# MoE phase: expert pass order, background generator steps, pool order of the extra weight buffers, and the final norm's mean step

A Trainium2 kernel in Tile, reviewed for correctness before it was run.

## The reference

~~~python
import jax, jax.numpy as jnp
from jax import lax
import numpy as np
D_MODEL = 1024
BATCH = 1
SEQ = 256
DEPTH = 2
HGRN_HEADS = 4
HGRN_HEAD_DIM = 128
HGRN_WIDTH = HGRN_HEADS * HGRN_HEAD_DIM
HGRN_CHUNK = 64
SB_HEADS = 8
SB_HEAD_DIM = 64
SB_WIDTH = SB_HEADS * SB_HEAD_DIM
SB_BLOCK = 128
FFN_DIM = 3584
N_EXPERTS = 8
TOP_K = 2
RMS_EPS = 1e-6
IN_WIDTH = 4 * HGRN_WIDTH + 3 * SB_WIDTH + 2 * D_MODEL
kernel_name = 'hybrid_hgrn2_stickbreak_moe'
def _split_points():
    sizes = [HGRN_WIDTH] * 4 + [SB_WIDTH] * 3 + [D_MODEL] * 2
    pts, acc = [], 0
    for s in sizes[:-1]:
        acc += s
        pts.append(acc)
    return pts
def rms_norm(x, g):
    x32 = x.astype(jnp.float32)
    y = x32 * lax.rsqrt(jnp.mean(x32 * x32, axis=-1, keepdims=True) + RMS_EPS)
    return (y * g.astype(jnp.float32)).astype(x.dtype)
def hgrn2_chunkwise(q, k, v, log_f):
    B, S, H, Dk = q.shape
    Dv = v.shape[-1]
    n = S // HGRN_CHUNK
    def to_chunks(t):
        return t.reshape(B, n, HGRN_CHUNK, H, t.shape[-1]).transpose(1, 0, 3, 2, 4)
    causal = jnp.tril(jnp.ones((HGRN_CHUNK, HGRN_CHUNK), dtype=bool))[:, :, None]
    def step(s_prev, inp):
        qb, kb, vb, fb = inp
        b = jnp.cumsum(fb, axis=2)
        diff = b[:, :, :, None, :] - b[:, :, None, :, :]
        decay = jnp.exp(jnp.where(causal, diff, -jnp.inf))
        scores = jnp.einsum('bhtd,bhtsd,bhsd->bhts', qb, decay, kb)
        o = (jnp.einsum('bhts,bhsv->bhtv', scores, vb)
             + jnp.einsum('bhtd,bhdv->bhtv', qb * jnp.exp(b), s_prev))
        b_last = b[:, :, -1:, :]
        s_new = (jnp.exp(b_last[:, :, 0, :])[..., None] * s_prev
                 + jnp.einsum('bhsd,bhsv->bhdv', kb * jnp.exp(b_last - b), vb))
        return s_new, o
    s0 = jnp.zeros((B, H, Dk, Dv), jnp.float32)
    _, o = lax.scan(step, s0, (to_chunks(q), to_chunks(k), to_chunks(v), to_chunks(log_f)))
    return o.transpose(1, 0, 3, 2, 4).reshape(B, S, H, Dv)
def stick_breaking_attention(q, k, v):
    B, S, H, d = q.shape
    scale = d ** -0.5
    outs = []
    for blk in range(S // SB_BLOCK):
        t0 = blk * SB_BLOCK
        kl = t0 + SB_BLOCK
        z = jnp.einsum('bthd,bshd->bhts', q[:, t0:kl], k[:, :kl]).astype(jnp.float32) * scale
        t_idx = t0 + jnp.arange(SB_BLOCK)[:, None]
        s_idx = jnp.arange(kl)[None, :]
        strict = s_idx < t_idx
        log_keep = jnp.where(strict, jax.nn.log_sigmoid(-z), 0.0)
        after = lax.cumsum(log_keep, axis=3, reverse=True) - log_keep
        w = jnp.where(strict, jnp.exp(jax.nn.log_sigmoid(z) + after), 0.0)
        outs.append(jnp.einsum('bhts,bshd->bthd', w, v[:, :kl].astype(jnp.float32)))
    return jnp.concatenate(outs, axis=1)
def hybrid_mixer(h, w_in, lb, out_norm, w_branch_a, w_branch_b, w_out):
    B, S, _ = h.shape
    proj = jnp.einsum('bsd,dn->bsn', h, w_in)
    hq, hf, hi, hog, sq, sk, sv, ga, gb = jnp.split(proj, _split_points(), axis=-1)
    def hh(t):
        return t.reshape(B, S, HGRN_HEADS, HGRN_HEAD_DIM).astype(jnp.float32)
    lb = lb.reshape(HGRN_HEADS, HGRN_HEAD_DIM)
    zf = hh(hf)
    log_f = jnp.logaddexp(jnp.log(lb), jnp.log1p(-lb) + jax.nn.log_sigmoid(zf))
    k_in = (1.0 - lb) * jax.nn.sigmoid(-zf)
    o_a = hgrn2_chunkwise(jax.nn.silu(hh(hq)), k_in, hh(hi), log_f)
    o_a = rms_norm(o_a, out_norm) * jax.nn.silu(hh(hog))
    o_a = o_a.reshape(B, S, HGRN_WIDTH).astype(h.dtype)
    def sh(t):
        return t.reshape(B, S, SB_HEADS, SB_HEAD_DIM)
    o_b = stick_breaking_attention(sh(sq), sh(sk), sh(sv)).reshape(B, S, SB_WIDTH).astype(h.dtype)
    y = (jax.nn.sigmoid(ga) * jnp.einsum('bsn,nd->bsd', o_a, w_branch_a)
         + jax.nn.sigmoid(gb) * jnp.einsum('bsn,nd->bsd', o_b, w_branch_b))
    return jnp.einsum('bsd,de->bse', y, w_out)
def swiglu(h, w_gate, w_up, w_down):
    a = jnp.einsum('...d,df->...f', h, w_gate)
    u = jnp.einsum('...d,df->...f', h, w_up)
    return jnp.einsum('...f,fd->...d', jax.nn.silu(a) * u, w_down)
def moe_swiglu(h, w_router, w_gate, w_up, w_down):
    B, S, D = h.shape
    t = h.reshape(B * S, D)
    logits = jnp.einsum('td,de->te', t, w_router).astype(jnp.float32)
    top_val, top_idx = lax.top_k(logits, TOP_K)
    top_w = jax.nn.softmax(top_val, axis=-1)
    combine = jnp.einsum('tk,tke->te', top_w, jax.nn.one_hot(top_idx, N_EXPERTS, dtype=jnp.float32))
    y = jnp.zeros((B * S, D), jnp.float32)
    for e in range(N_EXPERTS):
        y = y + combine[:, e:e + 1] * swiglu(t, w_gate[e], w_up[e], w_down[e]).astype(jnp.float32)
    return y.astype(h.dtype).reshape(B, S, D)
def setup_inputs(seed: int = 0) -> dict:
    key = jax.random.key(seed)
    ks = jax.random.split(key, 20)
    f32 = jnp.float32
    n_dense = (DEPTH + 1) // 2
    n_moe = DEPTH // 2
    res = (2 * DEPTH) ** -0.5
    def nrm(k, shape, fan_in, extra=1.0):
        return jax.random.normal(k, shape, f32) * (fan_in ** -0.5) * extra
    def gain(k, shape):
        return 1.0 + 0.02 * jax.random.normal(k, shape, f32)
    return {
        'x': jax.random.normal(ks[0], (BATCH, SEQ, D_MODEL), f32),
        'mix_norm': gain(ks[1], (DEPTH, D_MODEL)),
        'w_in': nrm(ks[2], (DEPTH, D_MODEL, IN_WIDTH), D_MODEL),
        'hgrn_lb_logits': 0.5 * jax.random.normal(ks[3], (DEPTH, HGRN_WIDTH), f32),
        'hgrn_out_norm': gain(ks[4], (DEPTH, HGRN_HEAD_DIM)),
        'w_branch_hgrn': nrm(ks[5], (DEPTH, HGRN_WIDTH, D_MODEL), HGRN_WIDTH),
        'w_branch_sb': nrm(ks[6], (DEPTH, SB_WIDTH, D_MODEL), SB_WIDTH),
        'w_out': nrm(ks[7], (DEPTH, D_MODEL, D_MODEL), D_MODEL, res),
        'ffn_norm': gain(ks[8], (DEPTH, D_MODEL)),
        'dense_w_gate': nrm(ks[9], (n_dense, D_MODEL, FFN_DIM), D_MODEL),
        'dense_w_up': nrm(ks[10], (n_dense, D_MODEL, FFN_DIM), D_MODEL),
        'dense_w_down': nrm(ks[11], (n_dense, FFN_DIM, D_MODEL), FFN_DIM, res),
        'moe_router': nrm(ks[12], (n_moe, D_MODEL, N_EXPERTS), D_MODEL),
        'moe_w_gate': nrm(ks[13], (n_moe, N_EXPERTS, D_MODEL, FFN_DIM), D_MODEL),
        'moe_w_up': nrm(ks[14], (n_moe, N_EXPERTS, D_MODEL, FFN_DIM), D_MODEL),
        'moe_w_down': nrm(ks[15], (n_moe, N_EXPERTS, FFN_DIM, D_MODEL), FFN_DIM, res),
        'final_norm': gain(ks[16], (D_MODEL,)),
    }
def reference(x, mix_norm, w_in, hgrn_lb_logits, hgrn_out_norm, w_branch_hgrn, w_branch_sb, w_out,
              ffn_norm, dense_w_gate, dense_w_up, dense_w_down, moe_router, moe_w_gate, moe_w_up,
              moe_w_down, final_norm):
    lb_all = jnp.cumsum(jax.nn.softmax(hgrn_lb_logits.astype(jnp.float32), axis=0), axis=0)
    lb_all = lb_all - lb_all[0:1]
    for layer in range(DEPTH):
        h = rms_norm(x, mix_norm[layer])
        x = x + hybrid_mixer(h, w_in[layer], lb_all[layer], hgrn_out_norm[layer],
                             w_branch_hgrn[layer], w_branch_sb[layer], w_out[layer])
        h = rms_norm(x, ffn_norm[layer])
        j = layer // 2
        if layer % 2 == 0:
            x = x + swiglu(h, dense_w_gate[j], dense_w_up[j], dense_w_down[j])
        else:
            x = x + moe_swiglu(h, moe_router[j], moe_w_gate[j], moe_w_up[j], moe_w_down[j])
    return rms_norm(x, final_norm)
_drawn_inputs = setup_inputs
def setup_inputs(seed=0):
    import zlib
    import numpy as np
    out = dict(_drawn_inputs(seed))
    spreads = {}
    factors = {'mix_norm': 2.672,
     'hgrn_lb_logits': 4.711,
     'hgrn_out_norm': 4.9,
     'final_norm': 8.161,
     'ffn_norm': 7.346}
    for name, (base, spread) in spreads.items():
        noise = np.random.default_rng([zlib.crc32(name.encode()), seed]).standard_normal(out[name].shape)
        drawn = base * np.exp(spread * noise) if base else spread * noise
        out[name] = __import__('jax').numpy.asarray(drawn.astype(out[name].dtype))
    for name, factor in factors.items():
        out[name] = (out[name] * factor).astype(out[name].dtype)
    return out
~~~

## The kernel before

This version passed the check below.

Parts that the change does not touch are left out, as marked.

~~~python
from contextlib import ExitStack
import concourse.bass as bass
import concourse.tile as tile
from concourse import mybir
from concourse._compat import with_exitstack
from concourse.masks import make_identity
F32 = mybir.dt.float32
F32R = mybir.dt.float32r
U32 = mybir.dt.uint32
U8 = mybir.dt.uint8
I32 = mybir.dt.int32
AF = mybir.ActivationFunctionType
ALU = mybir.AluOpType
P = 128
T = 256
NTB = 2
D = 1024
KB = 8
HH = 4
FFN = 3584
NFC = 7
NE = 8
EPS = 1e-6
RAW = 3
EXTRA = 6
LEAD = 2
CAPS = (96, 64) * 4
B4 = 12
@with_exitstack
def hybrid_trunk(ctx, tc, x, mix_norm, w_in, lb_logits, out_norm, w_br_a, w_br_b, w_out, ffn_norm,
# ... lines 31 to 33 left out
    const = ctx.enter_context(tc.tile_pool(name="const", bufs=1))
    rawp = ctx.enter_context(tc.tile_pool(name="rawp", bufs=RAW))
    big = ctx.enter_context(tc.tile_pool(name="big", bufs=3))
    small = ctx.enter_context(tc.tile_pool(name="small", bufs=2))
    psp = ctx.enter_context(tc.tile_pool(name="psp", bufs=8, space=bass.MemoryType.PSUM))
    parts = ctx.enter_context(ExitStack())
    hip, lop = (parts.enter_context(tc.tile_pool(name=n, bufs=3)) for n in ("hip", "lop"))
    def psum():
        return psp.tile([P, 512], F32, name="ps")
    def b8(name, dt=F32R):
        return big.tile([P, 2048], dt, name=name, tag="b8")
# ... lines 45 to 56 left out
    def cols(w, c0, by_col):
        src = w.rearrange("(k p) n -> p k n", p=P)[:, :, c0:c0 + 512]
        return [src[:, :, 256 * i:256 * i + 256] if by_col else src[:, 4 * i:4 * i + 4, :] for i in range(2)]
    def rows(w, r0, by_col=False):
        src = w[r0:r0 + 512, :].rearrange("(k p) n -> p k n", p=P)
        return [src[:, :, 512 * i:512 * i + 512] if by_col else src[:, 2 * i:2 * i + 2, :] for i in range(2)]
    def own(pool):
        return lambda: pool.tile([P, FFN], F32, name="raw")
    raw_own = own(rawp)
    class Stream:
        def __init__(self, units, parts, between=None, n_split=None):
            self.src = [h for u in units for h in u]
            self.hip, self.lop = parts
# ... lines 70 to 94 left out
        def split(self, eng=nc.vector, mid=None):
            raw, own = self.raws.pop(len(self.cut))
            view = lambda t: t.rearrange("p (a b) -> p a b", b=raw.shape[2])
            hi = view(self.hip.tile([P, 2048], F32R, name="whi"))
            lo = view(self.lop.tile([P, 2048], F32R, name="wlo"))
# ... lines 100 to 121 left out
    bg = []
    def tick():
        for g in list(bg):
            try:
# ... lines 126 to 128 left out
    def drain():
        while bg:
            tick()
    def proj_fm(ws, act, emit, nk=KB):
        ah, al = act
        for i in range(2):
            wh, wl = ws.get()
            n = wh.shape[2]
            for q in range(n // 256):
# ... lines 138 to 146 left out
                tick()
    def proj_tm(ws, act, emit, before=None, hook=None, ahead=False, by_half=False):
        pts = [None] * NTB
        def at(a, k, s):
            return a[k // 4][:, k % 4, s] if isinstance(a, list) else a[:, k, s]
        def go(tb, i, w, low_last=False):
            if pts[tb] is None:
                pts[tb] = psum()
# ... lines 155 to 177 left out
        for i in range(2):
            w = ws.get()
            for tb in range(NTB):
                go(tb, i, w)
                if i:
                    if ahead and tb:
                        ws.fill(3, eng=nc.gpsimd)
                    emit(tb, pts[tb])
                tick()
    x_sb = const.tile([P, NTB, D], F32, name="x_sb")
    xv = x.rearrange("b (t p) d -> p (b t) d", p=P)
    for n in range(2):
        nc.sync.dma_start(x_sb[:, 0, 512 * n:512 * n + 512], xv[:, 0, 512 * n:512 * n + 512])
    gain = const.tile([P, D], F32, name="gain")
    nc.sync.dma_start(gain, mix_norm[0:1, :].to_broadcast([P, D]))
    prow = const.tile([10, P], F32, name="prow")
    wr = const.tile([P, KB, NE], F32, name="wr")
    units = []
    for l in range(2):
        for c0, by_col in ((1024, False), (512, True), (0, True), (1536, False), (2048, True), (2560, True),
                           (3072, False), (3584, True), (4096, True), (4608, True), (5120, True)):
            units.append(cols(w_in[l], c0, by_col))
        units += [rows(w_br_a[l], 0, True), rows(w_br_b[l], 0, True)]
        units += [cols(w_out[l], c0, False) for c0 in (0, 512)]
        if l == 0:
            wg, wu, wd = d_gate[0], d_up[0], d_down[0]
            for fc in range(NFC):
                units += [cols(wg, 512 * fc, fc > 0), cols(wu, 512 * fc, fc > 0)]
                if fc:
                    units.append(rows(wd, 512 * (fc - 1)))
            units.append(rows(wd, 512 * (NFC - 1)))
    n_split = sum(map(len, units))
    expert_of = {}
    def wide(w, r):
        return [lambda k=k: expert_of[r](w).rearrange("(k p) n -> p k n", p=P)[:, k:k + 1, :] for k in range(KB)]
    def deep(w, r):
        def part(s, i):
# ... lines 215 to 217 left out
    for r in range(NE):
        units += [wide(m_gate[0], r), wide(m_up[0], r), deep(m_down[0], r)]
    expert_of[0] = lambda w: w[0]
    ws = Stream(units, (hip, lop), lambda: nc.sync.dma_start(x_sb[:, 1], xv[:, 1]), n_split)
# ... lines 222 to 226 left out
    ident = const.tile([P, P], F32, name="ident")
    make_identity(nc, ident)
    upper = const.tile([P, P], F32, name="upper")
    nc.gpsimd.memset(upper, 1.0)
    nc.gpsimd.affine_select(out=upper, in_=upper, pattern=[[1, P]], compare_op=ALU.is_gt, fill=0.0,
                            base=0, channel_multiplier=-1)
    ones = const.tile([P, P], F32, name="ones")
    nc.gpsimd.memset(ones, 1.0)
    slot = const.tile([P, P], F32, name="slot")
    nones = const.tile([P, P], F32, name="nones")
    nc.gpsimd.memset(nones, -1.0)
    nlower = const.tile([P, P], F32R, name="nlower")
    nc.gpsimd.affine_select(out=slot, in_=nones, pattern=[[-1, P]], compare_op=ALU.is_ge, fill=0.0,
                            base=0, channel_multiplier=1)
    nc.gpsimd.tensor_copy(nlower, slot)
    masks = const.tile([P, 7, P], U8, name="masks")
    nc.gpsimd.iota(slot, pattern=[[1, P]], base=0, channel_multiplier=0,
                   allow_small_or_imprecise_dtypes=True)
    class Norm:
        def __init__(self, g_row, xs):
            if g_row is not None:
                nc.scalar.dma_start(gain, g_row.to_broadcast([P, D]))
            self.xs = tb_view(xs)
            self.sq = small.tile([P, 4, NTB], F32, name="nsq")
        def half(self, tb, n):
            s = slice(512 * n, 512 * n + 512)
            nc.scalar.activation(self.xs[:, tb, s], x_sb[:, tb, s], AF.Square,
                                 accum_out=self.sq[:, n, tb:tb + 1])
            if n == 0:
                nc.vector.tensor_scalar(self.sq[:, 0, tb:tb + 1], self.sq[:, 0, tb:tb + 1], 1.0 / D, EPS,
                                        op0=ALU.mult, op1=ALU.add)
        def scale(self, tb):
            v, r, t = (self.sq[:, i, tb:tb + 1] for i in (1, 2, 3))
            nc.vector.scalar_tensor_tensor(v, v, 1.0 / D, self.sq[:, 0, tb:tb + 1], op0=ALU.mult,
                                           op1=ALU.add)
            rsqrt(v, r, t)
            self.apply(tb, 0)
        def apply(self, tb, n):
            r = self.sq[:, 2, tb:tb + 1]
            s = slice(512 * n, 512 * n + 512)
            nc.vector.scalar_tensor_tensor(self.xs[:, tb, s], x_sb[:, tb, s], r, gain[:, s],
                                           op0=ALU.mult, op1=ALU.mult)
        def flip(self, tb, put):
            for q in range(2):
                pt = psum()
                for j in range(4):
                    k = 4 * q + j
                    nc.tensor.transpose(pt[:, j * P:(j + 1) * P], self.xs[:, tb, k * P:(k + 1) * P], ident)
                put(slice(4 * q, 4 * q + 4), slice(tb * P, tb * P + P),
                    pt.rearrange("p (k t) -> p k t", t=P))
    def rsqrt(v, r, t):
# ... lines 278 to 280 left out
        nc.vector.tensor_tensor(t, t, v, op=ALU.mult)
        nc.vector.tensor_scalar(t, t, -0.5, 1.5, op0=ALU.mult, op1=ALU.add)
        nc.vector.tensor_tensor(r, r, t, op=ALU.mult)
    def add_x(tb, n, pt):
        v = x_sb[:, tb, 512 * n:512 * n + 512]
        nc.vector.tensor_tensor(v, v, pt, op=ALU.add)
    class Act:
        def __init__(self, norm):
            self.norm = norm
            self.hi, self.lo = k_view(b8("hT_hi")), k_view(b8("hT_lo"))
            self.pair = (self.hi, self.lo)
        def flip(self, tb):
# ... lines 293 to 295 left out
    log_exp_tables()
    norm = Norm(None, b8("xs", F32))
    act = Act(norm)
    for n in range(2):
# ... lines 300 to 310 left out
    pcol = const.tile([P, 10], F32, name="pcol")
    lbt = const.tile([P, 6, HH], F32, name="lbt")
    def lower_bounds():
        pt = psum()
        nc.tensor.transpose(pt[:, :10], prow, ident[:10, :10])
        nc.vector.tensor_copy(pcol, pt[:, :10])
        l0, l1 = pcol[:, 0:4], pcol[:, 4:8]
# ... lines 318 to 320 left out
        nc.scalar.activation(lbt[:, 1:3], lbt[:, 1:3], AF.Exp)
        nc.vector.tensor_tensor(lbt[:, 3], lbt[:, 1], lbt[:, 2], op=ALU.add)
        nc.vector.reciprocal(lbt[:, 3], lbt[:, 3])
        nc.vector.tensor_tensor(lbt[:, 1], lbt[:, 1], lbt[:, 3], op=ALU.mult)
        nc.vector.tensor_tensor(lbt[:, 2], lbt[:, 2], lbt[:, 3], op=ALU.mult)
        nc.vector.tensor_tensor(lbt[:, 4], lbt[:, 1], lbt[:, 2], op=ALU.add)
        nc.vector.tensor_tensor(lbt[:, 4], lbt[:, 4], lbt[:, 1], op=ALU.subtract)
        nc.vector.tensor_scalar(lbt[:, 5], lbt[:, 4], -1.0, 1.0, op0=ALU.mult, op1=ALU.add)
    def mixer(l, act, next_gain, next_name, follow):
        with tc.tile_pool(name="mix%d" % l, bufs=1) as sb:
            b4 = lambda n, shape, dt=F32: sb.tile(shape, dt, name=n, tag="b4", bufs=B4)
            hT = act.pair
            if l == 0:
                for n in range(7):
                    mask = sb.tile([P, 768], F32, name="mask", tag="ll")[:, :P]
# ... lines 336 to 372 left out
            am = sb.tile([P, NTB, HH, P], F32, name="am")
            ax = sb.tile([P, HH, P], F32, name="ax")
            og = b4("og", [P, NTB, 512])
            oa = [None, None]
            def hgrn():
# ... lines 378 to 423 left out
                for tb in range(NTB):
# ... lines 425 to 431 left out
                    on = sb.tile([P, 512], F32, name="on", bufs=2)
                    ss = sb.tile([P, 3, HH], F32, name="ssa", bufs=2)
# ... lines 434 to 472 left out
            def stick():
                ob[0], ob[1] = b4("obh", [P, HH, T], F32R), b4("obl", [P, HH, T], F32R)
                st = {}
                def pair(name, dt=F32):
                    return sb.tile([P, 768], dt, name=name).rearrange("p (i t) -> p i t", t=384)
# ... lines 478 to 587 left out
            return res[0]
    def flip_hot(sb, gt, th, tl):
        pt = psum()
        for j in range(4):
            nc.tensor.transpose(pt[:, j * P:(j + 1) * P], gt[:, j * P:(j + 1) * P], ident)
        split_to(th, tl, pt.rearrange("p (f t) -> p f t", t=P))
    def dense_ffn(act, next_gain, next_name, follow):
        with tc.tile_pool(name="ffn", bufs=1) as sb:
            acc = [[None, None], [None, None]]
            def down(fc, gh, gl, last=None, hook=None):
                def go(tb, n, i, w):
                    if acc[tb][n] is None:
                        acc[tb][n] = psum()
# ... lines 601 to 625 left out
            for fc in range(NFC):
                gh = sb.tile([P, 4, T], F32R, name="gh", bufs=2)
                gl = sb.tile([P, 4, T], F32R, name="gl", bufs=2)
                gt = sb.tile([P, 1024], F32, name="gt", bufs=2)
                if fc == 0:
# ... lines 631 to 635 left out
                    def first(gv=gv):
                        for tb in range(NTB):
                            s = slice(tb * P, tb * P + P)
                            flip_hot(sb, gv[:, tb], gh0[:, :, s], gl0[:, :, s])
                            yield
                    gh0, gl0 = gh, gl
                    bg.append(first())
                else:
                    gv = gt.rearrange("p (f t) -> p f t", t=T)
                    def ev_g(i, pt):
# ... lines 646 to 653 left out
                prev = (fc, gh, gl)
            nxt = Norm(next_gain, b8(next_name, F32))
            log_exp_tables()
            def last(tb, n, pt):
# ... lines 658 to 663 left out
            def hook():
                res.append(follow(nxt))
                res[0].flip(0)
            down(*prev, last=last, hook=hook)
            return res[0]
    class Routed:
        def __init__(self, norm):
            self.norm = norm
            self.hT = k_view(b8("hTr", F32))
        def flip(self, tb):
            self.norm.flip(tb, lambda k, t, v: nc.scalar.activation(self.hT[:, k, t], v, AF.Copy))
    def moe(act, wg, wu, wd):
        xs = act.norm.xs
        with tc.tile_pool(name="keep", bufs=1) as kp:
            posf = kp.tile([P, NTB, NE], F32, name="posf")
            comb = kp.tile([P, NTB, NE], F32, name="comb")
            left = kp.tile([P, 8], F32, name="left")
            left_i = kp.tile([P, 1], I32, name="left_i")
            gather_and_run(act, xs, posf, comb, left, left_i)
            rest_of_the_tokens(xs, posf, comb, left_i, wg, wu, wd)
    ov = out.rearrange("b (t p) d -> p (b t) d", p=P)
    def store(fin, tbs=range(NTB)):
        for tb in tbs:
            fin.scale(tb)
            for n in range(2):
                s = slice(512 * n, 512 * n + 512)
                if n:
                    fin.apply(tb, n)
                nc.sync.dma_start(ov[:, tb, s], fin.xs[:, tb, s])
    def gather_and_run(act, xs, posf, comb, left, left_i):
        with tc.tile_pool(name="rawx", bufs=EXTRA) as rawx, tc.tile_pool(name="moe", bufs=1) as sb:
            ws.load([own(rawx)] * EXTRA)
            t8 = lambda n, *shape, dt=F32: sb.tile([P, *shape], dt, name=n)
            posm, chosen, posr, combr = (t8(n, NTB, NE) for n in ("posm", "chosen", "posr", "combr"))
            wt, oh = t8("wt", NTB, 4), t8("oh", NTB, 2, NE)
            cnt, caps = t8("cnt", NE), t8("caps", NE)
            hT = act.hT
            scol = t8("scol", 4)
            nc.gpsimd.memset(scol, -9.0)
            for v, p0, n, s0 in ((0, 0, 64, 0), (1, 64, 64, 0), (2, 0, 64, 0), (2, 64, 32, 64), (2, 96, 32, 64),
                                 (3, 0, 32, 64), (3, 32, 32, 64), (3, 64, 64, 0)):
                nc.gpsimd.iota(scol[p0:p0 + n, v:v + 1], pattern=[[0, 1]], base=s0, channel_multiplier=1,
                               allow_small_or_imprecise_dtypes=True)
            def route(tb):
                pt = psum()
                for k in range(KB):
                    nc.tensor.matmul(pt[:, :NE], hT[:, k, tb * P:tb * P + P], wr[:, k, :], start=k == 0,
                                     stop=k == KB - 1)
                return pt
            def top2(tb, pt):
                lg = sb.tile([P, NE], F32, name="lg", bufs=2)
                nc.vector.tensor_copy(lg, pt[:, :NE])
                mx = sb.tile([P, 8], F32, name="mx", bufs=2)
                nc.vector.max(mx, lg)
                mi = sb.tile([P, 8], U32, name="mi", bufs=2)
                nc.vector.max_index(mi, mx, lg)
                mf = sb.tile([P, 2], F32, name="mf", bufs=2)
                nc.vector.tensor_copy(mf, mi[:, 0:2])
                for j in range(2):
                    nc.vector.tensor_scalar(oh[:, tb, j], slot[:, :NE], mf[:, j:j + 1], None, op0=ALU.is_equal)
                nc.vector.tensor_tensor(chosen[:, tb], oh[:, tb, 0], oh[:, tb, 1], op=ALU.add)
                return mx
            def softmax(tb, mx):
                w = wt[:, tb]
                nc.vector.tensor_scalar(w[:, 0:2], mx[:, 0:2], mx[:, 0:1], None, op0=ALU.subtract)
                nc.scalar.activation(w[:, 0:2], w[:, 0:2], AF.Exp)
                nc.vector.tensor_tensor(w[:, 2:3], w[:, 0:1], w[:, 1:2], op=ALU.add)
                nc.vector.reciprocal(w[:, 2:3], w[:, 2:3])
                nc.vector.tensor_scalar(w[:, 0:2], w[:, 0:2], w[:, 2:3], None, op0=ALU.mult)
                nc.vector.tensor_scalar(comb[:, tb], oh[:, tb, 0], w[:, 0:1], None, op0=ALU.mult)
                nc.vector.scalar_tensor_tensor(comb[:, tb], oh[:, tb, 1], w[:, 1:2], comb[:, tb],
                                               op0=ALU.mult, op1=ALU.add)
            p0 = route(0)
            act.flip(1)
            with behind(mybir.EngineType.DVE):
                mx0 = top2(0, p0)
            p1 = route(1)
            mx1 = top2(1, p1)
            pr = psum()
            with behind(mybir.EngineType.PE):
                nc.tensor.matmul(pr[:, 0:NE], upper, chosen[:, 0], start=True, stop=True)
                nc.tensor.matmul(pr[:, NE:2 * NE], ones, chosen[:, 0], start=True, stop=False)
                nc.tensor.matmul(pr[:, NE:2 * NE], upper, chosen[:, 1], start=False, stop=True)
            pv = pr[:, :2 * NE].rearrange("p (b e) -> p b e", e=NE)
            nc.vector.scalar_tensor_tensor(posm, pv, 1.0, chosen, op0=ALU.add, op1=ALU.mult)
            nc.vector.tensor_scalar(posm, posm, -1.0, None, op0=ALU.add)
            def rank():
                softmax(0, mx0)
                softmax(1, mx1)
                pc = psum()
                nc.tensor.matmul(pc[:, :NE], ones, chosen[:, 0], start=True, stop=False)
                nc.tensor.matmul(pc[:, :NE], ones, chosen[:, 1], start=False, stop=True)
                nc.vector.tensor_copy(cnt, pc[:, :NE])
                key, sel, prod = t8("key", NE), t8("sel", NE, NE), t8("prod", NE, NE)
                order, turn = t8("order", 8, dt=U32), t8("turn", 8)
                nc.vector.scalar_tensor_tensor(key, cnt, 8.0, slot[:, :NE], op0=ALU.mult, op1=ALU.subtract)
                nc.vector.tensor_scalar(key[:, 0:1], key[:, 0:1], 16.0 * T, None, op0=ALU.add)
                nc.vector.max(left, key)
                nc.vector.max_index(order, left, key)
                nc.vector.tensor_copy(turn.rearrange("p (i s) -> p s i", s=2),
                                      order.rearrange("p (s i) -> p s i", s=2))
                wide_ = lambda t: t[:, None, :].to_broadcast([P, NE, NE])
                nc.vector.tensor_tensor(sel, wide_(slot[:, :NE]), turn[:, :, None].to_broadcast([P, NE, NE]),
# ... lines 767 to 772 left out
                nc.vector.reduce_sum(caps, large, axis=mybir.AxisListType.X)
                nc.vector.tensor_scalar(caps, caps, 32.0, 64.0, op0=ALU.mult, op1=ALU.add)
                def of(r):
                    c = r // 2 + 4 * (r % 2)
                    reg = nc.values_load(order[0:1, c:c + 1], engines={mybir.EngineType.SP}, min_val=0,
                                         max_val=NE - 1, skip_runtime_bounds_check_because=
                                         "an index into the %d columns of key" % NE)
# ... lines 780 to 788 left out
            def gather(ranks, pos):
# ... lines 790 to 792 left out
                ohr = sb.tile([P, NTB, 160], F32, name="ohr")
                xg = sb.tile([P, KB, 160], F32, name="xg", bufs=2)
                for tb in range(NTB):
                    for r in ranks:
                        nc.vector.tensor_scalar(ohr[:, tb, first[r]:first[r] + CAPS[r]], slot[:, :CAPS[r]],
                                                pos(tb, r), None, op0=ALU.is_equal)
                yield
                for q in range(KB):
                    pt = psum()
                    for tb in range(NTB):
                        nc.tensor.matmul(pt[:, :n], xs[:, tb, q * P:(q + 1) * P], ohr[:, tb, :n],
                                         start=tb == 0, stop=tb == 1)
                    if q % 2:
                        nc.vector.tensor_copy(xg[:, q, :n], pt[:, :n])
                        yield
                    else:
                        nc.scalar.activation(xg[:, q, :n], pt[:, :n], AF.Copy)
                for r in ranks:
                    ready[r] = xg[:, :, first[r]:first[r] + CAPS[r]]
            back = {}
            def way_back(r, pos):
                yield
                oht = sb.tile([P, 2, T], F32R, name="oht", bufs=2)
                first = 2 if CAPS[r] > 64 else 0
                pt = psum()
                for tb in range(NTB):
                    diag = sb.tile([P, P], F32, name="diag", bufs=2)
                    nc.vector.tensor_scalar(diag, ident, pos(tb, r), None, op0=ALU.mult)
                    nc.tensor.matmul(pt[:, tb * P:tb * P + P], ones, diag, start=True, stop=True)
                for v in range(2):
                    nc.vector.tensor_scalar(oht[:, v], pt[:, :T], scol[:, first + v:first + v + 1], None,
                                            op0=ALU.is_equal)
                back[r] = oht
            def expert(r):
                xg, more = ready.pop(r), CAPS[r] > 64
                b8_ = lambda name: big.tile([P, 2048], F32, name=name, tag="b8")
                W = 448
                def hand_back(ts):
                    for _, owner in ts:
                        ws.load([owner])
                def project():
                    ps = [psum() for _ in range(4)]
                    p2 = [psum() for _ in range(2)] if more else []
                    for g in range(0, KB, 2):
                        ts = [ws.take() for _ in range(2)]
                        order = [(i, b) for i in range(2) for b in range(4)]
                        if g + 2 == KB:
                            order.sort(key=lambda o: o[1])
                        for i, b in order:
                            for h in range(2):
                                nc.tensor.matmul(ps[b][64 * h:64 * h + 64, :W], xg[:, g + i, 0:64],
                                                 ts[i][0][:, 0, 4 * W * h + W * b:4 * W * h + W * b + W],
                                                 start=g + i == 0, stop=g + i == KB - 1)
                        if not more:
                            hand_back(ts)
                        tick()
                        if more:
                            for b in range(2):
                                for i in range(2):
                                    for q in range(4):
                                        nc.tensor.matmul(p2[b][32 * q:32 * q + 32, :W], xg[:, g + i, 64:96],
                                                         ts[i][0][:, 0, 2 * W * q + W * b:2 * W * q + W * b + W],
                                                         start=g + i == 0, stop=g + i == KB - 1)
                            hand_back(ts)
                    return ps, p2
                gt = b8_("gt")[:, :4 * W]
                gt2 = sb.tile([P, 2 * W], F32, name="gt2") if more else None
                view = [(gt[:, W * b:W * b + W], b) for b in range(4)]
                view2 = [(gt2[:, W * b:W * b + W], b) for b in range(2)] if more else []
                ps, p2 = project()
                for (v, b), p in zip(view + view2, ps + p2):
                    nc.scalar.activation(v, p[:, :W], AF.Silu)
                ps, p2 = project()
                for (v, b), p in zip(view + view2, ps + p2):
                    nc.vector.tensor_tensor(v, p[:, :W], v, op=ALU.mult)
                th = b8_("th")[:, :14 * P].rearrange("p (a j t) -> p a j t", a=2, j=7)
                th2 = sb.tile([P, 7, P], F32, name="th2") if more else None
                flips = [(th[:, a], gt[:, 2 * W * a:2 * W * a + 2 * W]) for a in range(2)]
                if more:
                    flips.append((th2, gt2))
                def flip():
                    to, src = flips.pop(0)
                    pick = src.rearrange("p (i j) -> p j i", j=7)
                    for j0, j1 in ((0, 4), (4, 7)):
                        pt = psum().rearrange("p (j t) -> p j t", t=P)
                        for j in range(j0, j1):
                            nc.tensor.transpose(pt[:, j - j0], pick[:, j], ident)
                        nc.scalar.activation(to[:, j0:j1], pt[:, :j1 - j0], AF.Copy)
                flip()
                acc, acc2 = psum(), psum() if more else None
                for s in range(4):
                    ts = [ws.take() for _ in range(2)]
                    h, a = divmod(s, 2)
                    if s < 2 and flips:
                        flip()
                    units_ = [(t, o, divmod(7 * i + o, 2)) for i, (t, _) in enumerate(ts) for o in range(7)]
                    for t, o, (j, n) in units_:
                        nc.tensor.matmul(acc[64 * n:64 * n + 64], th[:, a, j, 64 * h:64 * h + 64], t[:, o],
                                         start=s == 0 and j == 0, stop=s == 3 and j == 6)
                        if not more and o == 6:
                            hand_back([ts[0 if n == 0 else 1]])
                    tick()
                    if more:
                        while flips:
                            flip()
                        for t, o, (j, n) in units_:
                            q = 2 * (1 - n) + j % 2
                            nc.tensor.matmul(acc2[32 * q:32 * q + 32], th2[:, j, 32 * s:32 * s + 32], t[:, o],
                                             start=s == 0 and j < 2, stop=s == 3 and j > 4)
                        hand_back(ts)
                        tick()
                return acc, acc2
            def scatter(r, accs, done):
                def parts(n):
                    eh, e_l = (sb.tile([P, 512], F32R, name=m) for m in ("eh", "el"))
                    if accs[1] is None:
                        split_to(eh, e_l, accs[0])
                    else:
                        for h in range(2):
                            s = slice(64 * h, 64 * h + 64)
                            split_to(eh[s], e_l[s], accs[h != n][s])
                    return eh, e_l
                def add(tb, n, e):
                    pt = psum()
                    for m in range(2):
                        nc.tensor.matmul(pt, oht[:, n, tb * P:tb * P + P], e[m], start=m == 0, stop=m == 1)
                    v = x_sb[:, tb, 512 * n:512 * n + 512]
                    nc.vector.scalar_tensor_tensor(v, pt, combr[:, tb, r:r + 1], v, op0=ALU.mult, op1=ALU.add)
                    done(tb, n)
                e = parts(0)
                yield
                oht = back.pop(r)
                if accs[1] is None:
                    for tb in range(NTB):
                        for n in range(2):
                            add(tb, n, e)
                        yield
                else:
                    for n in range(2):
                        if n:
                            e = parts(n)
                            yield
                        for tb in range(NTB):
                            add(tb, n, e)
                        yield
            for _ in gather((0,), lambda tb, r: posm[:, tb, 0:1]):
                pass
            groups = {0: (1, 2), 2: (3, 4), 4: (5, 6), 6: (7,)}
            with tc.manual_schedule(engines={mybir.EngineType.PE, mybir.EngineType.DVE}):
                rank()
                pos = lambda tb, r: posr[:, tb, r:r + 1]
                fin = None
                for r in range(NE):
                    last = r == NE - 1
                    bg.append(way_back(r, pos))
                    if last:
                        g = final_norm.rearrange("(o d) -> o d", o=1).to_broadcast([P, D])
                        ws.done = lambda: nc.sync.dma_start(gain, g)
                    if r in groups:
                        bg.append(gather(groups[r], pos))
                    accs = expert(r)
                    drain()
                    if last:
                        log_exp_tables()
                        fin = Norm(None, big.tile([P, 2048], F32, name="xs4", tag="b8"))
                        def done(tb, n):
                            if (tb, n) == (1, 1):
                                store(fin, (0,))
                            fin.half(tb, n)
                    bg.append(scatter(r, accs, done if last else lambda tb, n: None))
                drain()
                store(fin, (1,))
    def rest_of_the_tokens(xs, posf, comb, left_i, wg, wu, wd):
        with tc.tile_pool(name="hipm", bufs=3) as hipm, tc.tile_pool(name="lopm", bufs=3) as lopm, \
                tc.tile_pool(name="rest", bufs=1) as sb:
            def gathered(pos):
                ohr = sb.tile([P, NTB, P], F32, name="ohr")
                gh, gl = (sb.tile([P, KB, P], F32R, name=n) for n in ("gh", "gl"))
                for tb in range(NTB):
                    nc.vector.tensor_scalar(ohr[:, tb], slot, pos(tb), None, op0=ALU.is_equal)
                for q in range(KB):
                    pt = psum()
                    for tb in range(NTB):
                        nc.tensor.matmul(pt[:, :P], xs[:, tb, q * P:(q + 1) * P], ohr[:, tb], start=tb == 0,
                                         stop=tb == 1)
                    split_to(gh[:, q], gl[:, q], pt[:, :P])
                oht = sb.tile([P, T], F32R, name="oht")
                pt = psum()
                for tb in range(NTB):
                    nc.tensor.transpose(pt[:, tb * P:tb * P + P], ohr[:, tb], ident)
                nc.scalar.activation(oht, pt[:, :T], AF.Copy)
                return gh, gl, oht
            def expert(ws, gh, gl):
                acc = [psum(), psum()]
                def tok():
                    pt = psum()
                    for i in range(2):
                        wh, wl = ws.get()
                        for j in range(4):
                            k = 4 * i + j
                            mm3(pt, (gh[:, k, :], gl[:, k, :]), (wh[:, j, :], wl[:, j, :]), k == 0, k == KB - 1)
                    return pt
                for fc in range(NFC):
                    gt = sb.tile([P, 512], F32, name="gt", bufs=2)
                    nc.scalar.activation(gt, tok(), AF.Silu)
                    nc.vector.tensor_tensor(gt, tok(), gt, op=ALU.mult)
                    th, tl = (sb.tile([P, 512], F32R, name=n, bufs=2).rearrange("p (f t) -> p f t", t=P)
                              for n in ("th", "tl"))
                    flip_hot(sb, gt, th, tl)
                    for i in range(2):
                        wh, wl = ws.get()
                        for n in range(2):
                            for j in range(2):
                                f = 2 * i + j
                                ns = slice(512 * n, 512 * n + 512)
                                mm3(acc[n], (th[:, f], tl[:, f]), (wh[:, j, ns], wl[:, j, ns]),
                                    fc == 0 and f == 0, fc == NFC - 1 and f == 3)
                return acc
            most = nc.values_load(left_i[0:1, 0:1], min_val=0, max_val=T)
            with tc.If(most > 0):
                with tc.For_i(0, 2, 1):
                    with tc.For_i(0, NE, 1) as e:
                        def of(w):
                            return w[bass.ds(e, 1)].rearrange("e d f -> (e d) f")
                        more = []
                        for fc in range(NFC):
                            more += [cols(of(wg), 512 * fc, False), cols(of(wu), 512 * fc, False),
                                     rows(of(wd), 512 * fc)]
                        gh, gl, oht = gathered(lambda tb: posf[:, tb, bass.ds(e, 1)])
                        wse = Stream(more, (hipm, lopm))
                        wse.load([raw_own] * (RAW - 1))
                        acc = expert(wse, gh, gl)
                        for n in range(2):
                            eh, e_l = (sb.tile([P, 512], F32R, name=m, bufs=2) for m in ("eh", "el"))
# ... lines 1027 to 1037 left out
                fin = Norm(None, sb.tile([P, 2048], F32, name="xs5"))
# ... lines 1039 to 1047 left out
_INS = ['x', 'mix_norm', 'w_in', 'hgrn_lb_logits', 'hgrn_out_norm', 'w_branch_hgrn', 'w_branch_sb', 'w_out',
        'ffn_norm', 'dense_w_gate', 'dense_w_up', 'dense_w_down', 'moe_router', 'moe_w_gate', 'moe_w_up',
        'moe_w_down', 'final_norm']
_OUTS = [((1, 256, 1024), 'float32')]
def kernel(**inputs):
# ... lines 1053 to 1059 left out
    for name in _INS:
        a = _np.ascontiguousarray(inputs[name])
        arrays[f"in_{name}_dram"] = a
        args.append(nc.dram_tensor(f"in_{name}_dram", a.shape, _mybir.dt.from_np(a.dtype), kind="ExternalInput").ap())
    for i, (shape, dtype) in enumerate(_OUTS):
        dt = _mybir.dt.from_np(_np.dtype(dtype))
        args.append(nc.dram_tensor(f"out_{i}_dram", shape, dt, kind="ExternalOutput").ap())
# ... lines 1067 to 1072 left out
~~~

## The change

The change aims to keep PE and DVE from stalling in the manually ordered expert section. The 64-row and 32-row matmul passes alternate their order from one weight group to the next. `way_back` is cut into three steps, so that a DVE result is not needed by PE in the same tick, nor a PE result by DVE. The last norm defers its mean-and-epsilon step to `scale`, and the extra raw weight buffers sit above the `moe` pool with per-tile reuse waits so that their loads can start earlier.

~~~diff
--- before.py
+++ after.py
@@ -242,24 +242,27 @@
     masks = const.tile([P, 7, P], U8, name="masks")
     nc.gpsimd.iota(slot, pattern=[[1, P]], base=0, channel_multiplier=0,
                    allow_small_or_imprecise_dtypes=True)
     class Norm:
-        def __init__(self, g_row, xs):
+        def __init__(self, g_row, xs, late=False):
+            self.late = late
             if g_row is not None:
                 nc.scalar.dma_start(gain, g_row.to_broadcast([P, D]))
             self.xs = tb_view(xs)
             self.sq = small.tile([P, 4, NTB], F32, name="nsq")
         def half(self, tb, n):
             s = slice(512 * n, 512 * n + 512)
             nc.scalar.activation(self.xs[:, tb, s], x_sb[:, tb, s], AF.Square,
                                  accum_out=self.sq[:, n, tb:tb + 1])
-            if n == 0:
+            if n == 0 and not self.late:
                 nc.vector.tensor_scalar(self.sq[:, 0, tb:tb + 1], self.sq[:, 0, tb:tb + 1], 1.0 / D, EPS,
                                         op0=ALU.mult, op1=ALU.add)
         def scale(self, tb):
             v, r, t = (self.sq[:, i, tb:tb + 1] for i in (1, 2, 3))
-            nc.vector.scalar_tensor_tensor(v, v, 1.0 / D, self.sq[:, 0, tb:tb + 1], op0=ALU.mult,
-                                           op1=ALU.add)
+            s = self.sq[:, 0, tb:tb + 1]
+            if self.late:
+                nc.vector.tensor_scalar(s, s, 1.0 / D, EPS, op0=ALU.mult, op1=ALU.add)
+            nc.vector.scalar_tensor_tensor(v, v, 1.0 / D, s, op0=ALU.mult, op1=ALU.add)
             rsqrt(v, r, t)
             self.apply(tb, 0)
         def apply(self, tb, n):
             r = self.sq[:, 2, tb:tb + 1]
@@ -690,9 +693,10 @@
                 if n:
                     fin.apply(tb, n)
                 nc.sync.dma_start(ov[:, tb, s], fin.xs[:, tb, s])
     def gather_and_run(act, xs, posf, comb, left, left_i):
-        with tc.tile_pool(name="rawx", bufs=EXTRA) as rawx, tc.tile_pool(name="moe", bufs=1) as sb:
+        with tc.tile_pool(name="moe", bufs=1) as sb, \
+                tc.tile_pool(name="rawx", bufs=EXTRA, reuse_waits="tile") as rawx:
             ws.load([own(rawx)] * EXTRA)
             t8 = lambda n, *shape, dt=F32: sb.tile([P, *shape], dt, name=n)
             posm, chosen, posr, combr = (t8(n, NTB, NE) for n in ("posm", "chosen", "posr", "combr"))
             wt, oh = t8("wt", NTB, 4), t8("oh", NTB, 2, NE)
@@ -813,13 +817,17 @@
             def way_back(r, pos):
                 yield
                 oht = sb.tile([P, 2, T], F32R, name="oht", bufs=2)
                 first = 2 if CAPS[r] > 64 else 0
+                diags = []
+                for tb in range(NTB):
+                    diags.append(sb.tile([P, P], F32, name="diag", bufs=2))
+                    nc.vector.tensor_scalar(diags[tb], ident, pos(tb, r), None, op0=ALU.mult)
+                yield
                 pt = psum()
                 for tb in range(NTB):
-                    diag = sb.tile([P, P], F32, name="diag", bufs=2)
-                    nc.vector.tensor_scalar(diag, ident, pos(tb, r), None, op0=ALU.mult)
-                    nc.tensor.matmul(pt[:, tb * P:tb * P + P], ones, diag, start=True, stop=True)
+                    nc.tensor.matmul(pt[:, tb * P:tb * P + P], ones, diags[tb], start=True, stop=True)
+                yield
                 for v in range(2):
                     nc.vector.tensor_scalar(oht[:, v], pt[:, :T], scol[:, first + v:first + v + 1], None,
                                             op0=ALU.is_equal)
                 back[r] = oht
@@ -837,24 +845,27 @@
                         ts = [ws.take() for _ in range(2)]
                         order = [(i, b) for i in range(2) for b in range(4)]
                         if g + 2 == KB:
                             order.sort(key=lambda o: o[1])
-                        for i, b in order:
-                            for h in range(2):
-                                nc.tensor.matmul(ps[b][64 * h:64 * h + 64, :W], xg[:, g + i, 0:64],
-                                                 ts[i][0][:, 0, 4 * W * h + W * b:4 * W * h + W * b + W],
-                                                 start=g + i == 0, stop=g + i == KB - 1)
-                        if not more:
-                            hand_back(ts)
-                        tick()
-                        if more:
+                        def wide():
+                            for i, b in order:
+                                for h in range(2):
+                                    nc.tensor.matmul(ps[b][64 * h:64 * h + 64, :W], xg[:, g + i, 0:64],
+                                                     ts[i][0][:, 0, 4 * W * h + W * b:4 * W * h + W * b + W],
+                                                     start=g + i == 0, stop=g + i == KB - 1)
+                        def narrow():
                             for b in range(2):
                                 for i in range(2):
                                     for q in range(4):
                                         nc.tensor.matmul(p2[b][32 * q:32 * q + 32, :W], xg[:, g + i, 64:96],
                                                          ts[i][0][:, 0, 2 * W * q + W * b:2 * W * q + W * b + W],
                                                          start=g + i == 0, stop=g + i == KB - 1)
-                            hand_back(ts)
+                        passes = [wide] + [narrow] * more
+                        for m, go in enumerate(passes[::-1] if g % 4 else passes):
+                            go()
+                            if m == 0:
+                                tick()
+                        hand_back(ts)
                     return ps, p2
                 gt = b8_("gt")[:, :4 * W]
                 gt2 = sb.tile([P, 2 * W], F32, name="gt2") if more else None
                 view = [(gt[:, W * b:W * b + W], b) for b in range(4)]
@@ -885,23 +896,27 @@
                     h, a = divmod(s, 2)
                     if s < 2 and flips:
                         flip()
                     units_ = [(t, o, divmod(7 * i + o, 2)) for i, (t, _) in enumerate(ts) for o in range(7)]
-                    for t, o, (j, n) in units_:
-                        nc.tensor.matmul(acc[64 * n:64 * n + 64], th[:, a, j, 64 * h:64 * h + 64], t[:, o],
-                                         start=s == 0 and j == 0, stop=s == 3 and j == 6)
-                        if not more and o == 6:
-                            hand_back([ts[0 if n == 0 else 1]])
-                    tick()
-                    if more:
+                    def wide():
+                        for t, o, (j, n) in units_:
+                            nc.tensor.matmul(acc[64 * n:64 * n + 64], th[:, a, j, 64 * h:64 * h + 64], t[:, o],
+                                             start=s == 0 and j == 0, stop=s == 3 and j == 6)
+                            if not more and o == 6:
+                                hand_back([ts[0 if n == 0 else 1]])
+                    def narrow():
                         while flips:
                             flip()
                         for t, o, (j, n) in units_:
                             q = 2 * (1 - n) + j % 2
                             nc.tensor.matmul(acc2[32 * q:32 * q + 32], th2[:, j, 32 * s:32 * s + 32], t[:, o],
                                              start=s == 0 and j < 2, stop=s == 3 and j > 4)
+                    passes = [wide] + [narrow] * more
+                    for go in passes[::-1] if s % 2 else passes:
+                        go()
+                        tick()
+                    if more:
                         hand_back(ts)
-                        tick()
                 return acc, acc2
             def scatter(r, accs, done):
                 def parts(n):
                     eh, e_l = (sb.tile([P, 512], F32R, name=m) for m in ("eh", "el"))
@@ -953,9 +968,9 @@
                     accs = expert(r)
                     drain()
                     if last:
                         log_exp_tables()
-                        fin = Norm(None, big.tile([P, 2048], F32, name="xs4", tag="b8"))
+                        fin = Norm(None, big.tile([P, 2048], F32, name="xs4", tag="b8"), late=True)
                         def done(tb, n):
                             if (tb, n) == (1, 1):
                                 store(fin, (0,))
                             fin.half(tb, n)
~~~

## The check

The check is the build for the chip, then a run in the instruction-level simulator with its race detector on. The run must end, and the outputs must be finite and agree with the reference within bounds. The ways it can end:

A. it passes
B. a data race: two accesses to the same memory (SBUF, PSUM or DRAM) that nothing orders, a PSUM bank conflict among them
C. a semaphore race: a wait that different increments can meet, or an increment or clear that is not ordered with a wait and can change what the wait sees
D. deadlock or hang: instructions wait on each other for ever, whether the build finds the cycle, the simulator stops, or the run times out
E. NaN or inf turns up in an output or on the way
F. wrong values: finite, but they differ from the reference by more than the check allows
G. a read of memory that was never written or still holds another tile's data, or an access out of bounds
H. the build refuses the kernel: no space, an operand or instruction that the hardware rules do not allow, or a check of the builder such as low-precision accumulation
I. the chip stops the program with an error

## The review, before the run

**PSUM slots (highest risk).** `psp` has eight slots under one tag. PE and DVE run in written order, so a tile held across a tick could block PE for ever. `way_back` now holds `pt` from its third tick (matmuls) to its fourth (`is_equal`).

- Even r (CAPS 96): `ps` takes 4 and `p2` takes 2. The previous expert has one `acc`, and `parts(0)` reads it in tick 1, before the first `narrow` writes `p2`.
- In tick 3 the two scatter adds are transient, then `pt` makes 7, then gather's q=2 tile makes 8. Gather's q=3 tile needs only q=2's ACT copy, which waits for nothing later. In tick 4 `way_back` reads `pt` before gather's q=4. The peak is 8 and every release is reachable.
- Odd r (CAPS 64): `ps` takes 4, and `acc` and `acc2` take 2. `parts(1)` frees both in tick 3, ahead of `way_back` in `bg`. There is no gather on odd r. The peak is 8 in tick 2, when the two adds are transient.
- Second project: the six old tiles are freed by Silu on ACT. Every generator has finished by tick 6, inside the eight ticks of the two projects, so the down phase sees none of them.

**Generator completion.** `back[r] = oht` now comes two yields later. `drain()` follows `accs = expert(r)` and precedes `bg.append(scatter(r, ...))`, so `back.pop(r)` finds it. `oht` has two buffers for r-1 and r. The two `diag` tiles fill `bufs=2`; the next pair waits on matmuls already written earlier.

**Pass order in `project`.** `g % 4` is 0, 2, 0, 2, so `wide` leads, then `narrow`, in turn. They write different PSUM tiles. The flags `start=g + i == 0` and `stop=g + i == KB - 1` do not depend on which pass runs first. Each `g` still has one tick.

**Pass order in the down loop.** `narrow` goes first at s=1 and s=3. `th2` is flipped by `while flips` in `narrow` at s=0, where `wide` leads. `th[:, 1]` is flipped at the top of s=0. For `acc2`, `j < 2` starts each of the four q strips once and `j > 4` stops each once. Ticks stay at one per pass.

**Raw buffers.** `hand_back(ts)` now follows the tick for 64-slot experts, but still precedes the next `ws.take()`, so the count of loaded tiles at each take is unchanged. No generator takes from the stream. In the down loop, tile i=0 is returned at index 6 (n=0) and i=1 at index 13 (n=1), as before.

**Names.** The new `wide` and `narrow` are local to `project` and `expert` and are called within their own iteration, so no late binding occurs. The outer `wide(w, r)` was used earlier to build `units`, and `wide_` is distinct. `[narrow] * more` takes a Python bool.

**Norm.** With `late`, `half` writes the sum to `sq[:, n, tb]` and skips the mean-and-epsilon step. `scale` turns row 0 into mean plus epsilon in place, then adds row 1. For r=7 the adds run (0,0), (0,1), (1,0), (1,1). `store(fin, (0,))` comes at (1,1), after both halves of tb 0, and `store(fin, (1,))` comes after the drain. Each tb is scaled once, and the arithmetic is the same. All other norms keep `late=False`.

**Pools.** The same tiles are allocated; only the stacking of `moe` and `rawx` swaps, so the total space is unchanged. `rawx` now overlies other closed pools' bytes. What orders its first DMA after their readers is Tile's reuse tracking under `reuse_waits="tile"`. Waits limited to the overlapping tiles are sufficient, since an untouched tile gives no hazard. No mixer instruction depends on a `moe` or `rawx` tile, so the earlier loads close no cycle.

The place that deserves the least trust is `reuse_waits="tile"`: its handling cannot be seen in the code shown, and a missing wait or a refused argument would come from there. The eight-slot peak in tick 3 of even experts is second.

Chances: A 0.79, B 0.03, C 0.01, D 0.07, E 0.01, F 0.02, G 0.02, H 0.04, I 0.01.

Forecast: A.

## The result

The version passed the check. It also gave the right result on a Trainium2 chip.

## Which parts matter

Each of these was run through the same check:

- the change without its part at lines 694 to 821 (from `with tc.tile_pool(name="rawx", bufs=EXTRA) as rawx, tc.tile_pool(name=`) of the kernel before: passed the check

## Why

**Background steps and PSUM slots.** `psp` has `bufs=8`, and PE and DVE keep written order under `tc.manual_schedule(engines={mybir.EngineType.PE, mybir.EngineType.DVE})`. The split `way_back` writes `pt` in its third tick and reads it in its fourth.

For an even expert after r=0, six slots are held by `ps` and `p2`. In tick 3 the two adds of `scatter` come first. Their DVE reads, `nc.vector.scalar_tensor_tensor(v, pt, combr[:, tb, r:r + 1], ...)`, stand in code right behind their matmuls, so both slots come free before anything later is needed. `pt` is then the seventh and `gather`'s next tile the eighth. In tick 4 the `is_equal` reads precede `gather`'s next matmuls, because `way_back` was appended first.

For an odd expert, `ps` and the two accumulators of the expert before make six. `parts(1)`, in tick 3 and ahead of `way_back`, reads the last halves of both and frees them. There is no `gather` there.

**The two `diag` tiles.** Both are now written before either is read, so `bufs=2` is exactly what the code needs. With `bufs=1` (not run), on even experts from r=2, the order in code would be:

1. Tick 2: the first `diag` takes the slot, and the second `diag` write on DVE waits for it.
2. Tick 2, later: `gather`'s q=1 copy queues on DVE behind that write, so its PSUM tile stays held as the seventh.
3. Tick 3: the first add takes the eighth slot, and its read is also stuck on DVE. The second add on PE finds no slot.
4. Tick 3, later: the matmul that would release the first `diag` stands on PE behind that add.

That is a closed cycle.

**Alternating passes.** `wide` and `narrow` write different PSUM tiles, and both stay inside one weight group. Each accumulator therefore sees its terms in the old order. The flags `start=g + i == 0` and `start=s == 0 and j < 2` name the group and not the pass. In the down loop `narrow` leads only at odd s. At s=0 `wide` leads, and `while flips` inside `narrow` writes `th2` before its first read. Flags tied to whichever pass ran first would have left `p2` and `acc2` without a start, so their sums could have begun on stale data (not run).

**Weight buffers.** `hand_back(ts)` stands after both passes in `project`, so no raw tile is replaced before its last reader is written. It still precedes the next `ws.take()`.

**Late norm.** `if n == 0 and not self.late` and `if self.late` exclude each other, and `store` reaches each `tb` once. Had both steps run, the first half's sum would have been divided by `D` twice and the output would be wrong.

**What the runs decide.** The whole change passed in the simulator and was right on a chip. The change without its part at lines 694 to 821, which holds the pool order, `reuse_waits="tile"` and the `way_back` split, also passed. So the alternating passes and the late norm stand without that part.

The `way_back` split alone and the pool change alone were not run. What waits `reuse_waits="tile"` emits, and whether any of this saves time, is not shown.

## On a chip

The PSUM page of the Trainium skill says that the chip does not guard accumulation groups: a wrong first-matmul flag gives wrong numbers and no error. The chip run here gave the right result, which bears out the `start` flags under the new pass order for the inputs used. Whether timing on other runs could expose a missing wait in the reused pool bytes rests on nothing shown.

## The review in hindsight

The review forecast A and was right. The deciding step was the tick-by-tick count of `psp` slots for even and odd experts, with the finding that "In tick 4 `way_back` reads `pt` before gather's q=4". The checks of the `start` and `stop` flags and of the late norm also hold line by line.

One step was thin. It calls the two scatter adds of tick 3 "transient" without naming what frees them. Six held tiles, two adds and `pt` are nine requests on eight slots. What saves this is that each add's `scalar_tensor_tensor` is written directly behind its matmuls, ahead of `way_back`'s. The line was there to quote.

Its remaining doubt, `reuse_waits="tile"`, was fairly placed. The build accepted the argument and the run found no missing wait, but the code alone could not have closed it.

## What to carry to other kernels

When a background step is cut so that a tile lives across a yield, recount the slots of its tag tick by tick, in the order in which the generators are advanced, and name the instruction that frees each one. A temporary that was written and read in one trip may need one buffer per trip once its writes and reads are in separate steps. When two accumulation passes that write different PSUM banks swap order, check that their start and stop flags depend on the data index and not on which pass runs first. If the passes share a bank and quadrant, recheck instead which matmul is issued there first and whether it alone carries the start flag.
